# A change to a kernel

A Trainium2 kernel in Tile for eight cores. Each change is traced through the code before it is run; then its result is given, and at the end why.

## The inputs

From the reference program:

~~~python
D_MODEL = 1024
BATCH = 1
SEQ = 512
DEPTH = 1
HEAD_DIM = 64
MOBA_HEADS = 8
MOBA_BLOCK = 256
MOBA_TOPK = 3
SWA_Q_HEADS = 8
SWA_KV_HEADS = 2
SWA_WINDOW = 128
N_REL_BUCKETS = 32
REL_MAX_DISTANCE = 2048
D_FF = 4 * D_MODEL
Q_CHUNK = 128
NORM_EPS = 1e-6
MOBA_WIDTH = MOBA_HEADS * HEAD_DIM
SWA_Q_WIDTH = SWA_Q_HEADS * HEAD_DIM
SWA_KV_WIDTH = SWA_KV_HEADS * HEAD_DIM
N_ATTN_HEADS = MOBA_HEADS + SWA_Q_HEADS
IN_WIDTH = 3 * MOBA_WIDTH + SWA_Q_WIDTH + 2 * SWA_KV_WIDTH + 2 * D_MODEL
kernel_name = "hybrid_moba_swa_gated_block"
_drawn_inputs = setup_float32
def setup_float32(seed: int = 0) -> dict:
    key = jax.random.key(0)
    ks = jax.random.split(key, 20)
    f32 = jnp.float32
    nrm = lambda k, shape, s: jax.random.normal(k, shape, f32) * s
    return {
        "x": nrm(ks[0], (BATCH, SEQ, D_MODEL), 1.0),
        "rel_bias": nrm(ks[1], (N_REL_BUCKETS, N_ATTN_HEADS), 0.5),
        "g_mix": 1.0 + nrm(ks[2], (DEPTH, D_MODEL), 0.02),
        "w_in": nrm(ks[3], (DEPTH, D_MODEL, IN_WIDTH), D_MODEL ** -0.5),
        "b_gate": nrm(ks[4], (DEPTH, 2 * D_MODEL), 0.02),
        "q_norm_a": 1.0 + nrm(ks[5], (DEPTH, HEAD_DIM), 0.02),
        "k_norm_a": 1.0 + nrm(ks[6], (DEPTH, HEAD_DIM), 0.02),
        "q_norm_b": 1.0 + nrm(ks[7], (DEPTH, HEAD_DIM), 0.02),
        "k_norm_b": 1.0 + nrm(ks[8], (DEPTH, HEAD_DIM), 0.02),
        "sinks": nrm(ks[9], (DEPTH, SWA_Q_HEADS), 0.5),
        "w_branch_a": nrm(ks[10], (DEPTH, MOBA_WIDTH, D_MODEL), MOBA_WIDTH ** -0.5),
        "w_branch_b": nrm(ks[11], (DEPTH, SWA_Q_WIDTH, D_MODEL), SWA_Q_WIDTH ** -0.5),
        "w_out": nrm(ks[12], (DEPTH, D_MODEL, D_MODEL), D_MODEL ** -0.5),
        "g_ffn": 1.0 + nrm(ks[13], (DEPTH, D_MODEL), 0.02),
        "w_ff1": nrm(ks[14], (DEPTH, D_MODEL, D_FF), D_MODEL ** -0.5),
        "w_ff2": nrm(ks[15], (DEPTH, D_FF, D_MODEL), D_FF ** -0.5),
    }
def setup_float32(seed=0):
    import zlib
    import numpy as np
    out = dict(_drawn_inputs(seed))
    spreads = {}
    factors = {'g_mix': 8.0,
     'b_gate': 8.0,
     'q_norm_a': 8.0,
     'k_norm_a': 8.0,
     'q_norm_b': 8.0,
     'k_norm_b': 8.0,
     'sinks': 29.841,
     'g_ffn': 8.669}
    for name, (base, spread) in spreads.items():
        noise = np.random.default_rng([zlib.crc32(name.encode()), seed]).standard_normal(out[name].shape)
        drawn = base * np.exp(spread * noise) if base else spread * noise
        out[name] = __import__('jax').numpy.asarray(drawn.astype(out[name].dtype))
    for name, factor in factors.items():
        out[name] = (out[name] * factor).astype(out[name].dtype)
    return out
def setup_inputs():
    return {k: jnp.asarray(v).astype(jnp.bfloat16) for k, v in setup_float32(0).items()}
~~~

## The kernel

This version passes the check below.

~~~python
import numpy as np
import ml_dtypes
from concourse import mybir, bass
from concourse.libnrt import PhysicalAddress, get_dma_mask_from_physical, logical_to_physical_core_id
BF = mybir.dt.bfloat16
F16 = mybir.dt.float16
F32 = mybir.dt.float32
ACTF = mybir.ActivationFunctionType
ALU = mybir.AluOpType
NEG = -1e30
EPS = 1e-6
def input_shard_spec():
    return {
        "w_branch_a": (None, None, "hbm"),
        "w_branch_b": (None, None, "hbm"),
        "w_out": (None, "hbm", None),
        "w_ff1": (None, None, ("core_b", "hbm")),
        "w_ff2": (None, ("core_b", "hbm"), None),
    }
def peers(arm):
    lg = arm.logical
    base = lg - lg % 8
    return lg % 8, [PhysicalAddress.from_phys(logical_to_physical_core_id((base + r) % 128, arm.node_id_4, trn_type="TRN2")) for r in range(8)]
def split_masks(me, dsts, per):
    taken = 0
    order = sorted(range(len(dsts)), key=lambda i: bin(get_dma_mask_from_physical(me, dsts[i])).count("1"))
    masks = [0] * len(dsts)
    for i in order:
        free = get_dma_mask_from_physical(me, dsts[i]) & ~taken
        es = [e for e in range(16) if free >> e & 1][:per]
        assert len(es) == per
        m = sum(1 << e for e in es)
        taken |= m
        masks[i] = m
    return masks
def bucket(d):
    n = np.maximum(d, 0)
    nf = np.maximum(n, 1).astype(np.float32)
    large = 16 + (np.log(nf / np.float32(16)) / np.float32(np.log(2048 / 16)) * np.float32(16)).astype(np.int32)
    large = np.minimum(large, 31)
    return np.where(n < 16, n, large)
def host_consts():
    oh = np.zeros((33, 1024), np.float32)
    for n in range(640):
        d = 511 - n
        if d >= 0:
            oh[bucket(np.array(d)), n] = 1
        else:
            oh[32, n] = NEG
    for n in range(384):
        d = 255 - n
        if 0 <= d < 128:
            oh[bucket(np.array(d)), 640 + n] = 1
        else:
            oh[32, 640 + n] = NEG
    c = np.zeros((128, 4, 128), np.float32)
    c[:, 3] = np.eye(128) * (EPS / 1024)
    c[:, 0] = np.eye(128)
    c[:, 1] = np.eye(128)[::-1]
    c[:64, 2, :64] = 1 / 64
    c[64:, 2, 64:] = 1 / 64
    return oh.astype(ml_dtypes.bfloat16), c.reshape(128, 512).astype(ml_dtypes.bfloat16)
def ydma(me, ds):
    masks = [get_dma_mask_from_physical(me, d) for d in ds]
    every = 0
    for m in masks:
        every |= m
    return min(min(bin(m).count("1") for m in masks), bin(every).count("1") // len(ds))
def p2p(arm_pa, dst_pa):
    return get_dma_mask_from_physical(arm_pa, dst_pa)
def kernel(tc, ins, outs):
    nc = tc.nc
    out = outs[0]
    oh_np, c_np = host_consts()
    oh_d = nc.inline_tensor(oh_np, name="onehot_c")
    c_d = nc.inline_tensor(c_np, name="ident_c")
    w_in = ins["w_in"]
    x = ins["x"]
    POOL = [mybir.EngineType.Pool]
    def after(a, b):
        tc.add_manual_dep(a.ins, b.ins.name, mybir.DependencyInfo(mybir.DependencyClass.Sync, mybir.DependencyReason.DATA), reason="load order")
    with tc.sbuf_pool(name="sb", bufs=1) as sb, tc.sbuf_pool(name="rot", bufs=3) as rot, \
            tc.psum_pool(name="pt", bufs=2) as p_t, tc.psum_pool(name="pq", bufs=2) as p_q, \
            tc.psum_pool(name="pl", bufs=3) as p_l, tc.psum_pool(name="pv", bufs=1) as p_v, \
            tc.manual_schedule():
        pools = {"t": p_t, "q": p_q, "l": p_l, "v": p_v}
        def ps(tag, dt=F32, shape=(128, 512)):
            return pools[tag].tile(list(shape), dt, tag=tag, name="ps_" + tag)
        def sbt(shape, dt, nm):
            return sb.tile(list(shape), dt, name=nm)
        Y = sbt([128, 4, 2, 128], BF, "Y")
        XR = sbt([128, 8, 128], BF, "XR")
        H2 = sbt([128, 2, 8, 128], BF, "H2")
        RB = sbt([128, 3, 1024], BF, "RB")
        OG = sbt([128, 4, 1024], BF, "OG")
        eps = sbt([128, 1], F32, "eps")
        tbl = sbt([33, 2], BF, "tbl")
        warm = sbt([128, 512], BF, "warm")
        TB = sbt([128, 257], BF, "TB")
        TA = sbt([128, 512], BF, "TA")
        xt = [sbt([128, 1024], BF, f"xt{i}") for i in range(4)]
        cst = sbt([128, 4, 128], BF, "cst")
        oh = sbt([33, 1024], BF, "oh")
        vec = sbt([18, 128], BF, "vec")
        vgm = sbt([8, 128], BF, "vgm")
        wqkv = sbt([128, 8, 3, 128], BF, "wqkv")
        wg = sbt([128, 2, 8, 512], BF, "wg")
        x_own = sbt([128, 1024], BF, "x_own")
        wA = sbt([128, 4, 512], BF, "wA")
        wB = sbt([128, 4, 512], BF, "wB")
        wo = sbt([128, 4, 1024], BF, "wo")
        w1 = sbt([128, 8, 1024], BF, "w1")
        w2 = sbt([128, 8, 1024], BF, "w2")
        id16 = sbt([128, 128], F16, "id16")
        ones = sbt([128, 1], BF, "ones")
        u = sbt([1, 1024], BF, "u")
        idb = cst[:, 0, :]
        J = cst[:, 1, :]
        bo = cst[:, 2, :]
        nc.vector.memset(warm[:], 0.0)
        nc.vector.memset(eps[:], EPS)
        eps2 = sbt([128, 1], F32, "eps2")
        nc.vector.memset(eps2[:], EPS * EPS)
        lnh = sbt([128, 1], F32, "lnh")
        nc.vector.memset(lnh[:], float(np.log(0.5)))
        nc.vector.memset(tbl[:], 1.0)
        nc.vector.memset(ones[:], 1.0 / 1024)
        nc.vector.memset(RB[:], 0.0)
        nc.scalar.dma_start(out=cst[:], in_=c_d[:, :].rearrange("p (a b) -> p a b", a=4))
        nc.scalar.dma_start(out=vgm[:], in_=ins["g_mix"][0, :].rearrange("(t p) -> t p", p=128))
        nc.scalar.preload_act_table_set("natural_log_exp_and_others")
        ppid = nc.scalar.partition_id()
        def ldx(i):
            nc.sync.dma_start(out=xt[i][:], in_=x[0, i * 128:(i + 1) * 128, :])
        ldx(0)
        ldx(1)
        pid = nc.sync.partition_id()
        nc.gpsimd.dma_start(out=oh[:], in_=oh_d[:, :])
        pp = nc.gpsimd.partition_id()
        nc.gpsimd.dma_start(out=tbl[0:32, :], in_=ins["rel_bias"][:, :].rearrange("b (c h) -> b c h", c=2)[:, :, bass.ds(pp, 1)].rearrange("b c h -> b (c h)"))
        nc.gpsimd.dma_start(out=vec[8:9, 0:64], in_=ins["q_norm_a"][:, :])
        nc.gpsimd.dma_start(out=vec[8:9, 64:128], in_=ins["q_norm_b"][:, :])
        nc.gpsimd.dma_start(out=vec[9:10, 0:64], in_=ins["k_norm_a"][:, :])
        nc.gpsimd.dma_start(out=vec[9:10, 64:128], in_=ins["k_norm_b"][:, :])
        for b in range(2):
            nc.gpsimd.dma_start(out=vec[10 + 4 * b:14 + 4 * b, :], in_=ins["b_gate"][0, bass.ds(b * 1024 + (pp % 2) * 512, 512)].rearrange("(j p) -> j p", p=128))
        nc.gpsimd.dma_start(out=vec[0:8, :], in_=ins["g_ffn"][0, :].rearrange("(t p) -> t p", p=128))
        nc.gpsimd.dma_start(out=TB[:, 256:257], in_=ins["sinks"][:, bass.ds(pp, 1)].to_broadcast([128, 1]))
        def wcols(off, n):
            return w_in[0, :, bass.ds(off, n)].rearrange("(t p) c -> p t c", p=128)
        nc.sync.dma_start(out=wqkv[:, :, 1, 0:64], in_=wcols(512 + pid * 64, 64))
        nc.sync.dma_start(out=wqkv[:, :, 1, 64:128], in_=wcols(2048 + (pid // 4) * 64, 64))
        nc.sync.dma_start(out=wqkv[:, :, 0, 0:64], in_=wcols(pid * 64, 64))
        nc.sync.dma_start(out=wqkv[:, :, 0, 64:128], in_=wcols(1536 + pid * 64, 64))
        ldx(2)
        ldx(3)
        nc.sync.dma_start(out=wqkv[:, :, 2, 0:64], in_=wcols(1024 + pid * 64, 64))
        nc.sync.dma_start(out=wqkv[:, :, 2, 64:128], in_=wcols(2176 + (pid // 4) * 64, 64))
        def heat(n):
            hp = ps("v")
            for i in range(n):
                nc.tensor.matmul(hp[:], lhsT=warm[:, 0:128], rhs=warm[:], start=True, stop=True)
        heat(5)
        nc.vector.tensor_copy(id16[:], idb)
        with tc.collective(replica_groups=[list(range(8))], shared_outs=[Y[:], XR[:], H2[:, 1], RB[:], OG[:]], sems=14) as tcc:
            S = tcc.sems
            LSN = {}
            def fused(arm, ts):
                r = (arm.logical, arm.node_id_4)
                every = 0
                for t in ts:
                    every |= t.dma_engine_mask
                LSN[r] = LSN.get(r, 0) + bin(every).count("1")
                return tcc.remote_dma_fused(ts, local_sem=S[13])
            hT = sbt([128, 8, 512], BF, "hT")
            wq = sbt([128, 8, 3, 128], F16, "wq")
            qh = sbt([128, 512], F16, "qh")
            kh = sbt([128, 512], F16, "kh")
            V = sbt([128, 4, 128], BF, "V")
            GT = sbt([128, 2, 4, 128], F16, "GT")
            yT = sbt([64, 4, 2, 128], BF, "yT")
            gm = sbt([128, 8], F32, "gm")
            vt = sbt([128, 18], F32, "vt")
            hbg = sbt([128, 8], F32, "hbg")
            qn = sbt([128, 1], F32, "qn")
            kn = vt[:, 9:10]
            ss = sbt([128, 5], F32, "ss")
            ssb = sbt([128, 4], BF, "ssb")
            lr = sbt([128, 5], F32, "lr")
            ro = sbt([128, 1], F32, "ro")
            rh = sbt([128, 4], F32, "rh")
            hso = sbt([128, 1024], F16, "hso")
            hTo = sbt([128, 8, 128], F16, "hTo")
            xt.append(x_own)
            def stat(i, eng):
                junk = rot.tile([128, 1024], BF, name="junk")
                if eng == "a":
                    nc.scalar.activation(junk[:], xt[i][:], ACTF.Square, accum_out=ss[:, i:i + 1])
                else:
                    nc.vector.scalar_tensor_tensor(junk[:], xt[i][:], 1.0, xt[i][:], ALU.mult, ALU.mult, accum_out=ss[:, i:i + 1])
            tps = {}
            def trans(i):
                tps[i] = ps("t", BF, (128, 8, 128))
                for k in range(8):
                    nc.tensor.transpose(tps[i][:, k, :], xt[i][:, k * 128:(k + 1) * 128], idb)
            def evac(i, k0, k1, eng):
                c = slice(i * 128, (i + 1) * 128)
                (nc.vector.tensor_copy if eng == "v" else nc.scalar.copy)(hT[:, k0:k1, c], tps[i][:, k0:k1, :])
            qk = [None, None]
            def proj(h, k0=0, k1=8):
                if k0 == 0:
                    qk[h] = ps("q")
                for k in range(k0, k1):
                    for s in (1, 0):
                        nc.tensor.matmul(qk[h][:, s * 256:(s + 1) * 256], lhsT=wq[:, k, s, :], rhs=hT[:, k, h * 256:h * 256 + 256], start=(k == 0 and s == 1), stop=True, skip_group_check=True)
            vps_ = [None, None]
            def vproj(i):
                if i % 2 == 0:
                    vps_[i // 2] = ps("q")
                for k in range(8):
                    nc.tensor.matmul(vps_[i // 2][:, i % 2 * 128:(i % 2 + 1) * 128], lhsT=hT[:, k, i * 128:(i + 1) * 128], rhs=wq[:, k, 2, :], start=(k == 0), stop=(k == 7))
            def vevac(i, eng):
                if eng == "a":
                    nc.scalar.activation(V[:, i, :], vps_[i // 2][:, i % 2 * 128:(i % 2 + 1) * 128], ACTF.Copy, scale=rh[:, i:i + 1])
                else:
                    nc.vector.tensor_scalar(V[:, i, :], vps_[i // 2][:, i % 2 * 128:(i % 2 + 1) * 128], rh[:, i:i + 1], None, ALU.mult)
            sqs = [None, None]
            s2s = [None, None]
            lgs = [None, None]
            def sq(h):
                sqs[h] = rot.tile([128, 512], BF, name="sq")
                nc.scalar.activation(sqs[h][:], qk[h][:], ACTF.Square)
            def s2(h):
                s2s[h] = ps("l")
                nc.tensor.matmul(s2s[h][:], lhsT=bo, rhs=sqs[h][:], start=True, stop=False, skip_group_check=True)
                for s in range(2):
                    for i in range(2):
                        c = s * 256 + i * 128
                        nc.tensor.matmul(s2s[h][:, c:c + 128], lhsT=ssb[:, 2 * h + i:2 * h + i + 1].to_broadcast([128, 128]), rhs=cst[:, 3, :], start=False, stop=True, skip_group_check=True)
            def lnq(h):
                lgs[h] = rot.tile([128, 512], F32, name="lg")
                nc.scalar.activation(lgs[h][:], s2s[h][:], ACTF.Ln, bias=eps2[:])
            def expq(h):
                return nc.scalar.activation(lgs[h][:], lgs[h][:], ACTF.Exp, scale=-0.5)
            def qkn(h):
                c = slice(h * 256, h * 256 + 256)
                nc.vector.scalar_tensor_tensor(kh[:, c], qk[h][:, 256:512], kn, lgs[h][:, 256:512], ALU.mult, ALU.mult)
                nc.vector.scalar_tensor_tensor(qh[:, c], qk[h][:, 0:256], qn[:], lgs[h][:, 0:256], ALU.mult, ALU.mult)
            gps = [None, None]
            def gmm(b, j, m):
                if j == 0 and m == 0:
                    gps[b] = ps("q")
                o = gps[b][:, j * 128:(j + 1) * 128]
                for k in range(4 * m, 4 * m + 4):
                    nc.tensor.matmul(o, lhsT=wg[:, b, k, j * 128:(j + 1) * 128], rhs=hTo[:, k, :], start=(k == 0), stop=(k == 7))
            def gact():
                for b, j in ((0, 0), (0, 1), (1, 0), (1, 1), (0, 2), (0, 3), (1, 2), (1, 3)):
                    nc.scalar.activation(GT[:, b, j, :], gps[b][:, j * 128:(j + 1) * 128], ACTF.Tanh, bias=hbg[:, b * 4 + j:b * 4 + j + 1], scale=0.5)
            class T:
                pass
            def tile_(i, br):
                t = T()
                t.i, t.br, t.lo = i, br, 64 * br
                t.k0 = 0 if br == 0 else max(0, i - 1) * 128
                t.n = (i + 1) * 128 - t.k0
                t.ext = t.n + br
                return t
            def Lmm(t):
                t.L = ps("l")
                bias = TA[:, (3 - t.i) * 128:512] if t.br == 0 else TB[:, 256 - t.n:257]
                nc.tensor.matmul(t.L[:, 0:t.ext], lhsT=J, rhs=bias, start=True, stop=False, skip_group_check=True)
                nc.tensor.matmul(t.L[:, 0:t.n], lhsT=qh[t.lo:t.lo + 64, t.i * 128:(t.i + 1) * 128], rhs=kh[t.lo:t.lo + 64, t.k0:t.k0 + t.n], start=False, stop=True, skip_group_check=True)
            def mx(t):
                t.nm = rot.tile([128, 1], F32, name="nm", bufs=4)
                nc.vector.reduce_max(t.nm[:], t.L[:, 0:t.ext], axis=mybir.AxisListType.X, negate=True)
            def ex(t):
                t.P = rot.tile([128, 512], F16, name="P", bufs=4)
                t.l = rot.tile([128, 1], F32, name="l", bufs=4)
                return nc.scalar.activation(t.P[:, 0:t.ext], t.L[:, 0:t.ext], ACTF.Exp, bias=t.nm[:], accum_out=t.l[:])
            def dgn(t):
                t.rl = rot.tile([128, 1], F32, name="rl", bufs=4)
                nc.vector.reciprocal(t.rl[:], t.l[:])
                t.dg = rot.tile([128, 128], F16, name="dg", bufs=4)
                if True:
                    nc.vector.tensor_scalar(t.dg[:], id16[:], t.rl[:], None, ALU.mult)
            def ptm(t):
                t.pt = ps("t")
                for kb in range(t.n // 128):
                    nc.tensor.matmul(t.pt[:, kb * 128:(kb + 1) * 128], lhsT=t.P[:, kb * 128:(kb + 1) * 128], rhs=t.dg[:], start=True, stop=True)
            def pte(t, e):
                t.PT = rot.tile([128, 512], F16, name="PT")
                if e == "v":
                    nc.vector.tensor_copy(t.PT[:, 0:t.n], t.pt[:, 0:t.n])
                else:
                    nc.scalar.copy(t.PT[:, 0:t.n], t.pt[:, 0:t.n])
            yps = [None, None]
            def pvm(t):
                h = t.i // 2
                if yps[h] is None:
                    yps[h] = ps("v")
                c = (t.i % 2) * 256 + t.br * 128
                nb = t.n // 128
                for kb in range(nb):
                    nc.tensor.matmul(yps[h][0:64, c:c + 128], lhsT=V[:, t.k0 // 128 + kb, t.lo:t.lo + 64], rhs=t.PT[:, kb * 128:(kb + 1) * 128], start=(kb == 0), stop=(kb == nb - 1), skip_group_check=True)
            def yev(i, e):
                h = i // 2
                c = (i % 2) * 256
                return (nc.scalar.copy if e == "a" else nc.vector.tensor_copy)(yT[:, i, :, :].rearrange("p a b -> p (a b)"), yps[h][0:64, c:c + 256])
            trans(0)
            heat(1)
            stat(0, "a")
            evac(0, 0, 8, "v")
            gp0 = ps("v")
            nc.tensor.matmul(gp0[:, 0:8], lhsT=vgm[:], rhs=cst[0:8, 0, 0:8], start=True, stop=True)
            nc.vector.tensor_copy(gm[:], gp0[:, 0:8])
            trans(1)
            u0 = ps("q")
            nc.tensor.matmul(u0[0:1, :], lhsT=tbl[:, 0:1], rhs=oh[:, 0:512], start=True, stop=True)
            u1 = ps("q")
            nc.tensor.matmul(u1[0:1, 0:128], lhsT=tbl[:, 0:1], rhs=oh[:, 512:640], start=True, stop=True)
            nc.tensor.matmul(u1[0:1, 128:512], lhsT=tbl[:, 1:2], rhs=oh[:, 640:1024], start=True, stop=True)
            heat(5)
            stat(1, "a")
            evac(1, 0, 8, "v")
            nc.scalar.copy(u[:, 0:512], u0[0:1, :])
            nc.scalar.copy(u[:, 512:1024], u1[0:1, :])
            nc.vector.tensor_copy(ssb[:, 0:2], ss[:, 0:2])
            ua = u[:, :]
            nc.sync.dma_start(out=TA[:], in_=bass.AP(ua.tensor, ua.offset, [list(ua.ap[0]), [1, 128], [1, 512]]))
            nc.sync.dma_start(out=TB[:, 0:256], in_=bass.AP(ua.tensor, ua.offset + 640, [list(ua.ap[0]), [1, 128], [1, 256]]))
            nc.sync.dma_start(out=x_own[:], in_=x[0, bass.ds((pid // 2) * 128, 128), :])
            nc.sync.dma_start(out=wA[:], in_=ins["w_branch_a"][0].rearrange("(t p) c -> p t c", p=128))
            nc.sync.dma_start(out=wB[:], in_=ins["w_branch_b"][0].rearrange("(t p) c -> p t c", p=128))
            for b in range(2):
                for hh in range(2):
                    nc.sync.dma_start(out=wg[:, b, hh * 4:hh * 4 + 4, :], in_=w_in[0, hh * 512:(hh + 1) * 512, bass.ds(2304 + b * 1024 + (pid % 2) * 512, 512)].rearrange("(t p) c -> p t c", p=128))
            def ld1(f, hh):
                return nc.sync.dma_start(out=w1[:, hh * 4:hh * 4 + 4, f * 512:(f + 1) * 512], in_=ins["w_ff1"][0, hh * 512:(hh + 1) * 512, f * 512:(f + 1) * 512].rearrange("(t p) c -> p t c", p=128))
            for t in range(2):
                nc.sync.dma_start(out=wo[:, :, t * 512:(t + 1) * 512], in_=ins["w_out"][0, :, t * 512:(t + 1) * 512].rearrange("(t p) c -> p t c", p=128))
            ld1(0, 0)
            def sendy(tiles):
                for arm in tc.SwitchCoreId(POOL, n=512):
                    r, p_ = peers(arm)
                    me = p_[r].phys
                    dl = [d for i in tiles for d in (2 * i, 2 * i + 1)]
                    ms = split_masks(me, [p_[d].phys for d in dl], ydma(me, [p_[d].phys for d in dl]))
                    fused(arm, [bass.RemoteDMATransfer(dma_engine_mask=ms[j], src=bass.Src(yT[:, d // 2, :, :]),
                        dst=bass.Dst(Y[(r % 2) * 64:(r % 2) * 64 + 64, r // 2, :, :], rid=p_[d].rid, pnc=p_[d].pnc, write_sem=S[1].sem)) for j, d in enumerate(dl)])
            gsx = {"v": nc.vector, "p": nc.gpsimd}
            def wscale(o, i_, k, e):
                if e == "a":
                    nc.scalar.activation(o, i_, ACTF.Copy, scale=gm[:, k:k + 1])
                else:
                    gsx[e].tensor_scalar(o, i_, gm[:, k:k + 1], 1.0, ALU.mult, ALU.mult)
            def hto(g, e):
                if e == "a":
                    for k in range(4 * g, 4 * g + 4):
                        nc.scalar.activation(hTo[:, k, :], tps["o"][:, k, :], ACTF.Copy, scale=gm[:, k:k + 1])
                else:
                    gs = slice(g * 4, g * 4 + 4)
                    nc.vector.tensor_tensor(hTo[:, gs, :], tps["o"][:, gs, :], gm[:, gs].unsqueeze(2).to_broadcast([128, 4, 128]), ALU.mult)
            def otr():
                tps["o"] = ps("t", F16, (128, 8, 128))
                for k in range(8):
                    nc.tensor.transpose(tps["o"][:, k, :], hso[:, k * 128:(k + 1) * 128], id16[:])
            def lrr():
                nc.scalar.activation(lr[:], ss[:], ACTF.Ln, bias=eps[:], scale=1.0 / 1024)
                nc.scalar.activation(rh[:], lr[:, 0:4], ACTF.Exp, scale=-0.5, bias=lnh[:])
                nc.scalar.activation(ro[:], lr[:, 4:5], ACTF.Exp, scale=-0.5)
            def dvec():
                tps["d"] = ps("v")
                nc.tensor.matmul(tps["d"][:, 0:18], lhsT=vec[:], rhs=cst[0:18, 0, 0:18], start=True, stop=True)
            def dvt():
                nc.vector.tensor_copy(vt[:], tps["d"][:, 0:18])
                nc.vector.tensor_scalar(qn[:], vt[:, 8:9], 0.125, None, ALU.mult)
            def khq(h, s):
                c = slice(h * 256, h * 256 + 256)
                if s:
                    nc.vector.scalar_tensor_tensor(kh[:, c], qk[h][:, 256:512], kn, lgs[h][:, 256:512], ALU.mult, ALU.mult)
                else:
                    nc.vector.scalar_tensor_tensor(qh[:, c], qk[h][:, 0:256], qn[:], lgs[h][:, 0:256], ALU.mult, ALU.mult)
            tt = {}
            for i in range(4):
                for b in range(2):
                    tt[f"{i}{b}"] = tile_(i, b)
            do = {"ssb": lambda e: nc.vector.tensor_copy(ssb[:, 2:4], ss[:, 2:4]), "vps": lambda e: dvec(), "vt": lambda e: dvt(),
                  "lrr": lambda e: lrr(), "otr": lambda e: otr(),
                  "hso": lambda e: gsx[e].tensor_scalar(hso[:], x_own[:], ro[:], 1.0, ALU.mult, ALU.mult)}
            for k in range(8):
                do[f"qs{k}"] = lambda e, k=k: wscale(wq[:, k, 0:2, :], wqkv[:, k, 0:2, :], k, e)
                do[f"vs{k}"] = lambda e, k=k: wscale(wq[:, k, 2, :], wqkv[:, k, 2, :], k, e)
                for h in range(2):
                    do[f"p{h}_{k}"] = lambda e, h=h, k=k: proj(h, k, k + 1)
            for i in range(2, 5):
                do[f"st{i}"] = lambda e, i=i: stat(i, e)
                do[f"tr{i}"] = lambda e, i=i: trans(i)
                do[f"ev{i}"] = lambda e, i=i: evac(i, 0, 8, e)
            for h in range(2):
                do[f"sq{h}"] = lambda e, h=h: sq(h)
                do[f"s2{h}"] = lambda e, h=h: s2(h)
                do[f"lnq{h}"] = lambda e, h=h: lnq(h)
                do[f"expq{h}"] = lambda e, h=h: expq(h)
                do[f"kh{h}"] = lambda e, h=h: khq(h, 1)
                do[f"qh{h}"] = lambda e, h=h: khq(h, 0)
                do[f"ho{h}"] = lambda e, h=h: hto(h, e)
                for j in range(4):
                    for m in range(2):
                        do[f"g{h}{j}{m}"] = lambda e, h=h, j=j, m=m: gmm(h, j, m)
            for i in range(4):
                do[f"vp_{i}"] = lambda e, i=i: vproj(i)
                do[f"vv{i}"] = lambda e, i=i: vevac(i, e)
                do[f"ye{i}"] = lambda e, i=i: yev(i, e)
            for n, t in tt.items():
                for p, f in (("L", Lmm), ("mx", mx), ("ex", ex), ("dg", dgn), ("pt", ptm), ("pv", pvm)):
                    do[p + n] = lambda e, f=f, t=t: f(t)
                do["pe" + n] = lambda e, t=t: pte(t, e)
            YG = [[0], [1], [2], [3]]
            done = []
            SEQ = ("qs2:v qs4:a qs0:v qs5:v qs7:a p0_0:t qs1:v qs6:v qs3:a tr2:t st2:v p0_1:t ev2:a tr3:t vps:t p0_2:t ev3:v st3:a p0_3:t p0_4:t vt:v "
                   "p0_5:t vs6:p p0_6:t vs1:p p0_7:t ssb:v vs4:p p1_0:t sq0:a p1_1:t vs2:p p1_2:t vs3:p st4:a p1_3:t vs7:p s20:t vs0:p p1_4:t vs5:p "
                   "lrr:a p1_5:t p1_6:t lnq0:a p1_7:t hso:v sq1:a otr:t expq0:a s21:t ho0:a kh0:v qh0:v ho1:v lnq1:a L00:t L10:t expq1:a mx00:v L01:t "
                   "mx10:v ex00:a vp_2:t qh1:v ex10:a vp_3:t kh1:v dg00:v L11:t vv3:a dg10:v L30:t vv2:a mx11:v mx01:v pt00:t pt10:t ex11:a mx30:v "
                   "vp_0:t ex01:a dg11:v vp_1:t ex30:a dg01:v g000:t vv1:v L21:t pe10:a dg30:v pe00:a L20:t vv0:a mx21:v pt30:t ex21:a mx20:v pt01:t "
                   "pv00:t pv10:t pe01:a g001:t dg21:v ex20:a pv01:t L31:t ye0:v pe30:a g100:t mx31:v g101:t dg20:v pt11:t ex31:a g110:t pe11:v pt20:t "
                   "g111:t dg31:v pe20:a pv11:t pt31:t ye1:v pt21:t g010:t pe31:a pe21:v pv30:t pv31:t pv20:t ye3:a pv21:t g011:t ye2:a g020:t g021:t "
                   "g030:t g031:t g120:t g121:t g130:t g131:t").split()
            for n in SEQ:
                n, e = n.split(":")
                v_ = do[n](e)
                if n[:2] == "ye":
                    ev = v_
                    done.append(int(n[2]))
                    for g in YG:
                        if done[-1] in g and all(i in done for i in g):
                            sendy(g)
            nc.vector.tensor_scalar(hbg[:], vt[:, 10:18], 0.5, None, ALU.mult)
            pre = nc.scalar.preload_act_table_set("exp_and_others")
            after(pre, ev)
            gact()
            after(ld1(0, 1), pre)
            ld1(1, 0)
            ld1(1, 1)
            for arm in tc.SwitchCoreId(POOL, n=512):
                r, p_ = peers(arm)
                mine = [g for g in YG if r // 2 in g][0]
                tot = sum(ydma(p_[q].phys, [p_[d].phys for i in mine for d in (2 * i, 2 * i + 1)]) for q in range(8))
                tcc.wait_inc(S[1], tot, acquire=[Y[:]])
            mT = sbt([128, 4, 128], BF, "mT")
            Ap = ps("t")
            Bp = ps("t")
            ta = sbt([128, 4, 128], BF, "ta")
            tb = sbt([128, 4, 128], BF, "tb")
            for g in range(2):
                sl = slice(2 * g, 2 * g + 2)
                for (W, P_, bi, tt) in ((wA, Ap, 0, ta), (wB, Bp, 1, tb)):
                    for j in (2 * g, 2 * g + 1):
                        for t in range(4):
                            nc.tensor.matmul(P_[:, j * 128:(j + 1) * 128], lhsT=W[:, t, j * 128:(j + 1) * 128], rhs=Y[:, t, bi, :], start=(t == 0), stop=(t == 3))
                    nc.vector.scalar_tensor_tensor(tt[:, sl, :], GT[:, bi, sl, :], 1.0, P_[:, g * 256:g * 256 + 256].rearrange("p (a b) -> p a b", a=2), ALU.add, ALU.mult)
                nc.vector.tensor_tensor(mT[:, sl, :], ta[:, sl, :], tb[:, sl, :], ALU.add)
            x1p = [ps("l"), ps("l")]
            XS = sbt([128, 8, 128], BF, "XS")
            for kk in range(2):
                for j in range(8):
                    for k in (2 * kk, 2 * kk + 1):
                        nc.tensor.matmul(x1p[j // 4][:, (j % 4) * 128:(j % 4 + 1) * 128], lhsT=wo[:, k, j * 128:(j + 1) * 128], rhs=mT[:, k, :], start=(k == 0 and j % 4 == 0), stop=True, skip_group_check=True)
            for g in range(2):
                (nc.vector.tensor_copy if g else nc.scalar.copy)(XS[:, 4 * g:4 * g + 4, :].rearrange("p a b -> p (a b)"), x1p[g][:])
                sl = slice(4 * g, 4 * g + 4)
                for arm in tc.SwitchCoreId(POOL, n=512):
                    r, p_ = peers(arm)
                    me = p_[r].phys
                    q = p_[r ^ 1]
                    fused(arm, [bass.RemoteDMATransfer(dma_engine_mask=get_dma_mask_from_physical(me, q.phys), src=bass.Src(XS[:, sl, :]),
                        dst=bass.Dst(XR[:, sl, :], rid=q.rid, pnc=q.pnc, write_sem=S[2 + 10 * g].sem))])
                    tcc.wait_inc(S[2 + 10 * g], bin(get_dma_mask_from_physical(q.phys, me)).count("1"), acquire=[XR[:, sl, :]])
            heat(3)
            for j in range(8):
                nc.tensor.matmul(x1p[j // 4][:, (j % 4) * 128:(j % 4 + 1) * 128], lhsT=x_own[:, j * 128:(j + 1) * 128], rhs=idb, start=False, stop=True, skip_group_check=True)
            x1b = sbt([128, 8, 128], BF, "x1b")
            sq2 = sbt([128, 8, 128], BF, "sq2")
            for g in range(2):
                nc.tensor.matmul(x1p[g][:], lhsT=idb, rhs=XR[:, g * 4:g * 4 + 4, :].rearrange("p a b -> p (a b)"), start=False, stop=True, skip_group_check=True)
                for k in range(4):
                    kk = g * 4 + k
                    if g == 0:
                        la = nc.scalar.activation(H2[:, 0, kk, :], x1p[g][:, k * 128:(k + 1) * 128], ACTF.Copy, scale=vt[:, kk:kk + 1])
                    else:
                        lh = nc.vector.tensor_scalar(H2[:, 0, kk, :], x1p[g][:, k * 128:(k + 1) * 128], vt[:, kk:kk + 1], None, ALU.mult)
            nc.scalar.copy(x1b[:, 0:4, :].rearrange("p a b -> p (a b)"), x1p[0][:])
            nc.vector.tensor_copy(x1b[:, 4:8, :].rearrange("p a b -> p (a b)"), x1p[1][:])
            for arm in tc.SwitchCoreId(POOL, n=512):
                r, p_ = peers(arm)
                me = p_[r].phys
                q = p_[r ^ 2]
                fused(arm, [bass.RemoteDMATransfer(dma_engine_mask=get_dma_mask_from_physical(me, q.phys), src=bass.Src(H2[:, 0]),
                    dst=bass.Dst(H2[:, 1], rid=q.rid, pnc=q.pnc, write_sem=S[3].sem))])
                tcc.wait_inc(S[3], bin(get_dma_mask_from_physical(q.phys, me)).count("1"), acquire=[H2[:, 1]])
            for f in range(4):
                d = nc.sync.dma_start(out=w2[:, :, f * 256:(f + 1) * 256], in_=ins["w_ff2"][0, :, f * 256:(f + 1) * 256].rearrange("(t p) c -> p t c", p=128))
                after(d, lh)
            nc.gpsimd.tensor_tensor(sq2[:], x1b[:], x1b[:], ALU.mult)
            gT = sbt([128, 8, 2, 128], BF, "gT")
            r2 = sbt([128, 1], F32, "r2")
            x1r = sbt([128, 1024], BF, "x1r")
            for sl in range(2):
                for f in range(2):
                    zp = ps("t")
                    for k in range(8):
                        for ft in range(4):
                            c0 = f * 512 + ft * 128
                            nc.tensor.matmul(zp[:, ft * 128:(ft + 1) * 128], lhsT=w1[:, k, c0:c0 + 128], rhs=H2[:, sl, k, :], start=(k == 0 and ft == 0), stop=True, skip_group_check=True)
                    zr = rot.tile([128, 4, 128], BF, name="zr")
                    nc.scalar.activation(zr[:].rearrange("p a b -> p (a b)"), zp[:], ACTF.Relu)
                    nc.vector.tensor_tensor(gT[:, f * 4:f * 4 + 4, sl, :], zr[:], zr[:], ALU.mult)
                    if f == 0 and sl == 1:
                        sp = ps("v")
                        for k in range(8):
                            nc.tensor.matmul(sp[:, 0:1], lhsT=sq2[:, k, :], rhs=ones[:], start=(k == 0), stop=(k == 7))
                        nc.vector.tensor_scalar(r2[:], sp[:, 0:1], EPS, None, ALU.add)
                        nc.vector.reciprocal(r2[:], r2[:])
                        xrp = ps("q", BF, (128, 8, 128))
                        for k in range(8):
                            nc.tensor.transpose(xrp[:, k, :], x1b[:, k, :], idb)
                        nc.scalar.copy(x1r[:], xrp[:].rearrange("p a b -> p (a b)"))
            SB = sbt([128, 2, 1024], BF, "SB")
            base = sbt([128, 1024], F32, "base")
            sm = sbt([128, 1024], BF, "sm")
            FIN = sbt([128, 1024], BF, "FIN")
            CB = [0, 288, 576, 832, 1024]
            own = {}
            def mm2(c):
                cs = slice(CB[c], CB[c + 1])
                for sl in ((0, 1) if c == 0 else (1, 0)):
                    pp = ps("q" if sl else "l")
                    for f in range(8):
                        nc.tensor.matmul(pp[:, 0:CB[c + 1] - CB[c]], lhsT=gT[:, f, sl, :], rhs=w2[:, f, cs], start=(f == 0), stop=(f == 7))
                    nc.scalar.copy(SB[:, sl, cs], pp[:, 0:CB[c + 1] - CB[c]])
                    if sl == 0:
                        p0 = pp
                pp = p0
                own[c] = p0
                if c < 2:
                    nc.vector.scalar_tensor_tensor(base[:, cs], pp[:, 0:CB[c + 1] - CB[c]], r2[:], x1r[:, cs], ALU.mult, ALU.add)
            def send_rb(c):
                cs = slice(CB[c], CB[c + 1])
                for arm in tc.SwitchCoreId(POOL, n=512):
                    r, p_ = peers(arm)
                    me = p_[r].phys
                    ts = []
                    qs = [r ^ 1, r ^ 2, r ^ 3]
                    ms = split_masks(me, [p_[q].phys for q in qs], 5)
                    for j, q in enumerate(qs):
                        o = (q % 2) * 64
                        ts.append(bass.RemoteDMATransfer(dma_engine_mask=ms[j], src=bass.Src(SB[o:o + 64, 0 if j == 0 else 1, cs]),
                            dst=bass.Dst(RB[o:o + 64, j, cs], rid=p_[q].rid, pnc=p_[q].pnc, write_sem=S[4 + c].sem)))
                    fused(arm, ts)
            def wait_rb(c):
                cs = slice(CB[c], CB[c + 1])
                tcc.wait_inc(S[4 + c], 15, acquire=[RB[:, :, cs]])
            def fin(c):
                cs = slice(CB[c], CB[c + 1])
                if c >= 2:
                    o = own[c][:, 0:CB[c + 1] - CB[c]]
                    for j in range(3):
                        nc.tensor.matmul(o, lhsT=idb, rhs=RB[:, j, cs], start=False, stop=True, skip_group_check=True)
                    nc.vector.scalar_tensor_tensor(FIN[:, cs], o, r2[:], x1r[:, cs], ALU.mult, ALU.add)
                    return
                nc.vector.tensor_tensor(sm[:, cs], RB[:, 0, cs], RB[:, 1, cs], ALU.add)
                nc.vector.tensor_tensor(sm[:, cs], sm[:, cs], RB[:, 2, cs], ALU.add)
                nc.vector.scalar_tensor_tensor(FIN[:, cs], sm[:, cs], r2[:], base[:, cs], ALU.mult, ALU.add)
            def own_og(c):
                cs = slice(CB[c], CB[c + 1])
                nc.scalar.copy(OG[0:64, 0, cs], FIN[0:64, cs])
            def send_og(c):
                cs = slice(CB[c], CB[c + 1])
                for arm in tc.SwitchCoreId(POOL, n=512):
                    r, p_ = peers(arm)
                    me = p_[r].phys
                    o = (r % 2) * 64
                    if r:
                        fused(arm, [bass.RemoteDMATransfer(dma_engine_mask=get_dma_mask_from_physical(me, p_[0].phys), src=bass.Src(FIN[o:o + 64, cs]),
                            dst=bass.Dst(OG[o:o + 64, r // 2, cs], rid=p_[0].rid, pnc=p_[0].pnc, write_sem=S[8 + c].sem))])
            def wait_og(c):
                cs = slice(CB[c], CB[c + 1])
                for arm in tc.SwitchCoreId(POOL, n=512):
                    r, p_ = peers(arm)
                    if r == 0:
                        tot = sum(bin(get_dma_mask_from_physical(p_[s].phys, p_[0].phys)).count("1") for s in range(1, 8))
                        tcc.wait_inc(S[8 + c], tot, acquire=[OG[:, :, cs]])
                (nc.scalar if c == 3 else nc.sync).dma_start(out=out[0, :, cs].rearrange("(q p) c -> p q c", p=128), in_=OG[:, :, cs], cond=((ppid if c == 3 else pid) == 0))
            mm2(0)
            send_rb(0)
            mm2(1)
            wait_rb(0)
            send_rb(1)
            fin(0)
            mm2(2)
            send_og(0)
            own_og(0)
            wait_rb(1)
            send_rb(2)
            fin(1)
            mm2(3)
            send_rb(3)
            wait_og(0)
            own_og(1)
            send_og(1)
            wait_rb(2)
            fin(2)
            own_og(2)
            wait_og(1)
            send_og(2)
            wait_rb(3)
            fin(3)
            own_og(3)
            send_og(3)
            wait_og(2)
            wait_og(3)
            for arm in tc.SwitchCoreId(POOL, n=512):
                r, p_ = peers(arm)
                tcc.wait_inc(S[13], LSN[(arm.logical, arm.node_id_4)], acquire_for_writing=[yT[:], XS[:], H2[:, 0], SB[:], FIN[:]], block_collective=True)
~~~

## The check

Each version is built for the chip and then run in the instruction-level simulator with its race detector on. The run must end, and the outputs must be finite and agree with the reference within bounds. A version can fail by a data race, a semaphore race, a deadlock, NaN or inf, wrong values, a read of memory that it has not written, or a refusal by the build. The simulator fills memory that was never written with NaN and refuses most reads of bytes that still belong to an earlier tile. Tile gives a tile its slot at its first write; tiles of one tag take their slots in the order in which the code first writes them, while other ready work may be reordered; a deadlock over slots is found when the kernel is built.

## Change 1, to the kernel above

~~~diff
--- before.py
+++ after.py
@@ -329,11 +329,11 @@
             nc.sync.dma_start(out=TA[:], in_=bass.AP(ua.tensor, ua.offset, [list(ua.ap[0]), [1, 128], [1, 512]]))
             nc.sync.dma_start(out=TB[:, 0:256], in_=bass.AP(ua.tensor, ua.offset + 640, [list(ua.ap[0]), [1, 128], [1, 256]]))
             nc.sync.dma_start(out=x_own[:], in_=x[0, bass.ds((pid // 2) * 128, 128), :])
-            nc.sync.dma_start(out=wA[:], in_=ins["w_branch_a"][0].rearrange("(t p) c -> p t c", p=128))
-            nc.sync.dma_start(out=wB[:], in_=ins["w_branch_b"][0].rearrange("(t p) c -> p t c", p=128))
             for b in range(2):
                 for hh in range(2):
                     nc.sync.dma_start(out=wg[:, b, hh * 4:hh * 4 + 4, :], in_=w_in[0, hh * 512:(hh + 1) * 512, bass.ds(2304 + b * 1024 + (pid % 2) * 512, 512)].rearrange("(t p) c -> p t c", p=128))
+            nc.sync.dma_start(out=wA[:], in_=ins["w_branch_a"][0].rearrange("(t p) c -> p t c", p=128))
+            nc.sync.dma_start(out=wB[:], in_=ins["w_branch_b"][0].rearrange("(t p) c -> p t c", p=128))
             def ld1(f, hh):
                 return nc.sync.dma_start(out=w1[:, hh * 4:hh * 4 + 4, f * 512:(f + 1) * 512], in_=ins["w_ff1"][0, hh * 512:(hh + 1) * 512, f * 512:(f + 1) * 512].rearrange("(t p) c -> p t c", p=128))
             for t in range(2):
@@ -417,14 +417,14 @@
                 do["pe" + n] = lambda e, t=t: pte(t, e)
             YG = [[0], [1], [2], [3]]
             done = []
-            SEQ = ("qs2:v qs4:a qs0:v qs5:v qs7:a p0_0:t qs1:v qs6:v qs3:a tr2:t st2:v p0_1:t ev2:a tr3:t vps:t p0_2:t ev3:v st3:a p0_3:t p0_4:t vt:v "
-                   "p0_5:t vs6:p p0_6:t vs1:p p0_7:t ssb:v vs4:p p1_0:t sq0:a p1_1:t vs2:p p1_2:t vs3:p st4:a p1_3:t vs7:p s20:t vs0:p p1_4:t vs5:p "
-                   "lrr:a p1_5:t p1_6:t lnq0:a p1_7:t hso:v sq1:a otr:t expq0:a s21:t ho0:a kh0:v qh0:v ho1:v lnq1:a L00:t L10:t expq1:a mx00:v L01:t "
-                   "mx10:v ex00:a vp_2:t qh1:v ex10:a vp_3:t kh1:v dg00:v L11:t vv3:a dg10:v L30:t vv2:a mx11:v mx01:v pt00:t pt10:t ex11:a mx30:v "
-                   "vp_0:t ex01:a dg11:v vp_1:t ex30:a dg01:v g000:t vv1:v L21:t pe10:a dg30:v pe00:a L20:t vv0:a mx21:v pt30:t ex21:a mx20:v pt01:t "
-                   "pv00:t pv10:t pe01:a g001:t dg21:v ex20:a pv01:t L31:t ye0:v pe30:a g100:t mx31:v g101:t dg20:v pt11:t ex31:a g110:t pe11:v pt20:t "
-                   "g111:t dg31:v pe20:a pv11:t pt31:t ye1:v pt21:t g010:t pe31:a pe21:v pv30:t pv31:t pv20:t ye3:a pv21:t g011:t ye2:a g020:t g021:t "
-                   "g030:t g031:t g120:t g121:t g130:t g131:t").split()
+            SEQ = ("qs4:v qs7:a qs2:v qs1:v qs3:a qs0:v tr2:t qs6:v qs5:a st2:v p0_0:t ev2:a p0_1:t p0_2:t p0_3:t st3:v p0_4:t tr3:t p0_5:t vs6:p "
+                   "ssb:v p0_6:t ev3:v vs1:p p0_7:t vs5:p sq0:a vs7:p p1_0:t p1_1:t vs0:p st4:a p1_2:t vs2:p s20:t vs3:p p1_3:t vs4:p lrr:a vps:t "
+                   "p1_4:t vt:v p1_5:t lnq0:a p1_6:t hso:v p1_7:t expq0:a otr:t sq1:a qh0:v ho1:a kh0:v s21:t ho0:v L10:t lnq1:a L11:t mx10:v vp_0:t "
+                   "expq1:a mx11:v L00:t ex10:a kh1:v vp_1:t ex11:a dg10:v L01:t vv1:a qh1:v pt10:t mx01:v g100:t mx00:v g101:t dg11:v ex00:a L31:t "
+                   "ex01:a pt11:t dg00:v L21:t pe11:a dg01:v L20:t pe10:a mx31:v vv0:a mx21:v pt00:t pt01:t ex31:a g110:t mx20:v g111:t ex21:a L30:t "
+                   "dg31:v pe00:a ex20:a pt31:t pv00:t mx30:v vp_2:t pe31:a pe01:a dg20:v vp_3:t ex30:a pv01:t pv11:t vv3:v pt20:t ye0:a vv2:v pv10:t "
+                   "g120:t pe20:a dg30:v g121:t dg21:v pt30:t ye1:v pt21:t pe30:a g130:t pe21:v pv31:t pv20:t pv30:t pv21:t g131:t ye3:v ye2:a g000:t "
+                   "g001:t g010:t g011:t g020:t g021:t g030:t g031:t").split()
             for n in SEQ:
                 n, e = n.split(":")
                 v_ = do[n](e)
@@ -528,7 +528,7 @@
             base = sbt([128, 1024], F32, "base")
             sm = sbt([128, 1024], BF, "sm")
             FIN = sbt([128, 1024], BF, "FIN")
-            CB = [0, 288, 576, 832, 1024]
+            CB = [0, 288, 576, 896, 1024]
             own = {}
             def mm2(c):
                 cs = slice(CB[c], CB[c + 1])
~~~

### Trace

1. The diff, hunk by hunk.
- Hunk 1 moves the `wA` and `wB` loads on the sync queue behind the four `wg` loads.
- Hunk 2 replaces `SEQ`. It touches PSUM tags `q` (2 slots), `l` (3), `t` (2), `v` (1), and rotating tags `P`, `dg`, `nm`, `l`, `rl` (4 slots) and `PT`, `sq`, `lg`, `junk` (3 slots). Engine letters change too, for example `st3:v` and `ye0:a`.
- Hunk 3 changes `CB` to `[0, 288, 576, 896, 1024]`. Chunk 2 becomes 320 columns and chunk 3 becomes 128.

2. Hunk 1. Does anything need `wA` before the `wg` loads? The first reader of `wA` is the `P_` matmul after `tcc.wait_inc(S[1], ...)`. The reader of `wg` is `gmm`. All six loads write separate tiles, and Tile orders each reader behind its own load. Only arrival times change.

3. Hunk 3. Chunk 2's matmul output is 320 fp32, or 1280 bytes, inside a 2 KiB bank. `mm2`, `send_rb`, `fin`, `send_og` and `wait_og` all form `cs` from `CB`, so sender and receiver slices agree. `wait_rb` expects 15, which is three transfers on masks of 5 engines (`split_masks(..., 5)`). That count does not depend on width. The `c < 2` branch covers chunks 0 and 1, whose widths are unchanged.

4. Hunk 2, projection inputs. Order: `qs4 qs7 qs2 qs1 qs3 qs0 tr2 qs6 qs5 st2 p0_0`. All eight `qs` precede `p0_0`. `ev2` and `ev3` precede `p1_0`, which reads `hT` columns 256:512. `st2` and `st3` precede `ssb`, and `ssb` precedes `s20`. `st4` precedes `lrr`, and `lrr` precedes `hso`. `vps` then `vt` precede `qh0`, so `qn` and `kn` are written first. All eight `vs` precede `vp_0`. Each read has its writer ahead of it.

5. Tag `q`. First writes run `u0, u1, qk0, qk1, vps_[0]` (`vp_0`), `gps[1]` (`g100`), `vps_[1]` (`vp_2`), `gps[0]` (`g000`). `vps_[0]` needs `qk0` free, and `sq0`, `qh0`, `kh0` precede it. `gps[1]` needs `qk1` free, and `sq1`, `kh1`, `qh1` precede it. `gps[1]` is then held until `gact`. `vps_[1]` can take the slot of `vps_[0]` after `vv1` and `vv0`. `gps[0]` can take the slot of `vps_[1]` after `vv3` and `vv2`. With slots drawn from a free pool this closes; a fixed rotation would not, so this place alone decides nothing.

6. Tag `l`: `s20, s21, L10, L11, L00, L01, L31, L21, L20, L30`. The fourth, `L11`, needs `lnq0`, which is earlier. `L00` needs `lnq1`, `L01` needs `ex10`, `L31` needs `ex11`, `L21` needs `ex00`, `L20` needs `ex01`, and `L30` needs `ex31`. Every one is written earlier in `SEQ`.

7. Tag `t`: `tr2, tr3, otr, pt10, pt11, pt00, pt01, pt31, pt20, pt30, pt21`. `pt11` needs the `otr` slot after `ho1` and `ho0`. `pt00` and `pt01` need `pe11` and `pe10`, both earlier. `pt31` needs `pe00`, also earlier. Tags `P` and `dg`: the fifth tile, at `ex31` and `dg31`, needs `pt10`, earlier. These hold.

8. Tag `PT`. `pte` says `t.PT = rot.tile([128, 512], F16, name="PT")`, with no `bufs`, so the pool's `bufs=3` applies. A slot comes back only after its reader `pvm` has run. The relevant stretch is:
`pe11:a ... pe10:a ... pe00:a ex20:a pt31:t pv00:t mx30:v vp_2:t pe31:a pe01:a dg20:v vp_3:t ex30:a pv01:t pv11:t vv3:v pt20:t ye0:a vv2:v pv10:t`.
- `pe11`, `pe10`, `pe00` fill the three slots.
- `pv00` frees the slot of tile 00.
- `pe31` takes it. Live now: PT11, PT10, PT31.
- `pe01` is the next first write and finds no slot.

9. Which release can serve `pe01`? PT11 is freed by `pv11`, PT10 by `pv10`, and PT31 by `pv31`. On TensorE the order is `pv00`, `vp_2`, `vp_3`, `pv01`, `pv11`, `pt20`, `pv10`, ..., `pv31`. `pv01` has `rhs=t.PT` of tile 01, which `pe01` writes. So `pv01` waits for `pe01`, `pe01` waits for one of `pv11`, `pv10`, `pv31`, and all three stand behind `pv01`. The Trainium skill's TensorE page says MATMULs start and complete in program order, so the PE cannot slip `pv11` past a waiting `pv01`.

10. Could the scheduler itself place `pv11` ahead of `pv01`? The block runs under `tc.manual_schedule()`, and `SEQ` is written as an explicit order per engine. The inside of that mode is not printed, so a reordering is the one possible escape. Fixed rotation does not help: `pe31` would then want PT11's slot, freed by `pv11` behind `pv01`, behind `pe01`, behind `pe31` on ScalarE.

11. Does the earlier order have the same shape, which would make step 9 mistaken? There `pe21:v` is written with PT30, PT20 and PT31 live, also with no free slot. But its next PE entry is `pv30`, which needs only PT30 and frees it, so `pe21` on VectorE simply waits. No `pv` ahead of `pv30` reads PT21. The new order differs exactly here: the first `pv` behind the full tag reads the tile that cannot get its slot.

12. Remaining places. `yps[0]` gets `pv00, pv01, pv11, pv10`; `ye0` follows the first two and `ye1` follows all four. `yps[1]` starts at `pv31` after `ye1`. `vv2` and `vv3` precede `pv31`. Each `pvm` group runs contiguously, so its `start` clears no open group. No further fault appears.

13. Weighing. The `PT` cycle among `pe01`, `pv01` and `pv11` holds for both ways of handing out slots, given the written engine orders. It is met at build time, before any value is computed. The other reorderings and both smaller hunks close. The forecast is a deadlock over the three `PT` slots; the only doubt is whether the scheduler may reorder TensorE work here.

Verdict before the run: it deadlocks (chance of passing: 10 in 100).

### Result

The version deadlocked.

~~~text
concourse.bass_interp.DeadlockException: Deadlock detected!
Tile PT_538 (needed by I-539, InstTensorCopy from kernel.py::295) is waiting for a slot of tag 'PT' (without tag= or offset=, a tile's tag is its name) of pool 'rot' (bufs=3); all of that tag's slots are held by PT_472, PT_481, PT_536.
If the tiles on a line above must be live at the same time, raise bufs= for their tag or give some of them another tag.
Core 0, ins I-554, InstActivation from kernel.py::279 deadlocked waiting for instruction I-539, InstTensorCopy from kernel.py::295 to start in instruction I-554
Core 0, ins I-555, InstMatmult from kernel.py::304 deadlocked waiting for instruction I-539, InstTensorCopy from kernel.py::295 to complete in instruction I-555
Core 0, ins I-556, InstMatmult from kernel.py::304 deadlocked waiting for instruction I-555, InstMatmult from kernel.py::304 to start in instruction I-556
Core 0, ins I-557, InstMatmult from kernel.py::304 deadlocked waiting for instruction I-556, InstMatmult from kernel.py::304 to start in instruction I-557
Core 0, ins I-560, InstMatmult from kernel.py::289 deadlocked waiting for instruction I-557, InstMatmult from kernel.py::304 to start in instruction I-560
Core 0, ins I-561, InstMatmult from kernel.py::289 deadlocked waiting for instruction I-560, InstMatmult from kernel.py::289 to start in instruction I-561
Core 0, ins I-562, InstMatmult from kernel.py::289 deadlocked waiting for instruction I-561, InstMatmult from kernel.py::289 to start in instruction I-562
Core 0, ins I-563, InstTensorCopy from kernel.py::308 deadlocked waiting for instruction I-555, InstMatmult from concourse/ker
~~~

## Trying a fix

Steps 8 and 9 found it: PT_538 is tile 01's `PT`; PT_472, PT_481 and PT_536 are tiles 11, 10 and 31. I-555, `pv01`, waits for I-539, `pe01`; I-556 and I-557, `pv11`, stand behind. A repair must issue a release before `pv01`; `pv11` is nearest.

~~~diff
--- before.py
+++ after.py
@@ -423,5 +423,5 @@
                    "expq1:a mx11:v L00:t ex10:a kh1:v vp_1:t ex11:a dg10:v L01:t vv1:a qh1:v pt10:t mx01:v g100:t mx00:v g101:t dg11:v ex00:a L31:t "
                    "ex01:a pt11:t dg00:v L21:t pe11:a dg01:v L20:t pe10:a mx31:v vv0:a mx21:v pt00:t pt01:t ex31:a g110:t mx20:v g111:t ex21:a L30:t "
-                   "dg31:v pe00:a ex20:a pt31:t pv00:t mx30:v vp_2:t pe31:a pe01:a dg20:v vp_3:t ex30:a pv01:t pv11:t vv3:v pt20:t ye0:a vv2:v pv10:t "
+                   "dg31:v pe00:a ex20:a pt31:t pv00:t mx30:v vp_2:t pe31:a pe01:a dg20:v vp_3:t ex30:a pv11:t pv01:t vv3:v pt20:t ye0:a vv2:v pv10:t "
                    "g120:t pe20:a dg30:v g121:t dg21:v pt30:t ye1:v pt21:t pe30:a g130:t pe21:v pv31:t pv20:t pv30:t pv21:t g131:t ye3:v ye2:a g000:t "
                    "g001:t g010:t g011:t g020:t g021:t g030:t g031:t").split()
~~~

`pv11` reads PT11 and `V` blocks 0 and 1, all written earlier, so it frees a slot for `pe01`, and `pv01` follows. `pe20` then takes PT01's slot, `pe30` PT10's, and `pe21` PT31's after `pv31`. The groups in `yps[0]` stay contiguous on disjoint columns. The risk is a later fault that the build stop hid; tags `q`, `l`, `t`, `P` and `dg` close on a recount. Chance of passing: 88 in 100.

The patched version passed the check.

The pass confirms that moving `pv11:t` ahead of `pv01:t` cures the fault and that no hidden second fault fails this check; nothing was run on a chip. It keeps the change's load order and its `CB`, and gives up only the place of `pv01` before `pv11`. The cause's "A repair must issue a release before `pv01`" is too strong: a fourth `PT` slot would also have served `pe01`. Neither smaller hunk was tested alone.

## Why change 1 failed

A tile needs a free slot of its tag at its first write, and where that write finds no free slot, some release must be able to run without waiting, directly or through the order of an engine's queue, for that write. The rule comes from the message and from the order in `SEQ`. In the earlier order three `PT` tiles were live at `pe21` too, but the next TensorE entry, `pv30`, read a tile already written and freed its slot.

On a chip. The build stops while the instructions are being ordered, so no program exists and nothing reaches a chip.

The trace in hindsight. The forecast of a deadlock was right, and steps 8 and 9 decided it. One sentence of step 2 is false: the six loads do not all write separate tiles, since the four `wg` loads write disjoint parts of the one tile `wg`. Its conclusion stands, because those parts do not overlap. Step 10's doubt is settled by the message, since I-556 waits for I-555 to start, and by the pass of the patched version, which changes only the order of those two entries. Step 5's free-pool assumption is settled for `PT`: `PT_536` holds a slot while `PT_472` and `PT_481` still hold theirs. Under fixed rotation `pe31`, not `pe01`, would have been the blocked write.

To carry over. When a change reorders a hand-written schedule, walk each tag's first writes with its slot count. At every write that finds no free slot, check that some release of that tag can run without the waiting write, the waiting tile's readers, or anything queued behind them on their engines.
